# Cross-partition maximum moved from GpSimd to TensorE, with weight preparation batched into groups that share one reduction

A Trainium2 kernel in Tile, reviewed for correctness before it was run.

## The reference

~~~python
import math
import jax, jax.numpy as jnp
from jax import lax
import numpy as np
D_MODEL = 1024
BATCH = 1
SEQ = 2048
DEPTH = 2
MEM_LEN = 256
MIX_W = D_MODEL
GROUP_W = MIX_W // 4
N_FOX_HEADS = 4
N_SB_HEADS = 4
N_MLA_HEADS = 4
N_MEM_HEADS = 4
HEAD_DIM = GROUP_W // 4
MLA_Q_RANK = 256
MLA_KV_RANK = 128
MLA_NOPE = HEAD_DIM
MLA_ROPE = 32
MLA_V = GROUP_W // N_MLA_HEADS
ROPE_THETA = 10000.0
BLOCK_Q = 128
LN_EPS = 1e-5
RMS_EPS = 1e-6
FOX_FORGET_BIAS_INIT = 3.0
DEEPNORM_ALPHA = (2 * DEPTH) ** 0.25
DEEPNORM_BETA = (8 * DEPTH) ** -0.25
SPLIT_SIZES = (GROUP_W, GROUP_W, GROUP_W, N_FOX_HEADS,
               GROUP_W, GROUP_W, GROUP_W,
               MLA_Q_RANK, MLA_KV_RANK, MLA_ROPE,
               GROUP_W,
               MIX_W)
IN_COLS = sum(SPLIT_SIZES)
kernel_name = 'hybrid_fox_stickbreak_mla_memory_deepnorm'
def _layer_norm(x, g, b):
    xf = x.astype(jnp.float32)
    mu = jnp.mean(xf, axis=-1, keepdims=True)
    var = jnp.mean(jnp.square(xf - mu), axis=-1, keepdims=True)
    y = (xf - mu) * lax.rsqrt(var + LN_EPS) * g.astype(jnp.float32) + b.astype(jnp.float32)
    return y.astype(x.dtype)
def _rms_norm(x, g):
    xf = x.astype(jnp.float32)
    y = xf * lax.rsqrt(jnp.mean(jnp.square(xf), axis=-1, keepdims=True) + RMS_EPS)
    return (y * g.astype(jnp.float32)).astype(x.dtype)
def _heads(t, n):
    b, s, _ = t.shape
    return t.reshape(b, s, n, -1).transpose(0, 2, 1, 3)
def _merge(t):
    b, h, s, d = t.shape
    return t.transpose(0, 2, 1, 3).reshape(b, s, h * d)
def _rope(x, positions):
    half = x.shape[-1] // 2
    inv_freq = ROPE_THETA ** (-jnp.arange(half, dtype=jnp.float32) / half)
    ang = positions.astype(jnp.float32)[:, None] * inv_freq[None, :]
    ang = ang.reshape((ang.shape[0],) + (1,) * (x.ndim - 3) + (half,))
    cos, sin = jnp.cos(ang), jnp.sin(ang)
    xf = x.astype(jnp.float32)
    x1, x2 = xf[..., :half], xf[..., half:]
    return jnp.concatenate([x1 * cos - x2 * sin, x1 * sin + x2 * cos], axis=-1).astype(x.dtype)
def _sweep_query_blocks(block_fn, per_query):
    b, h, s = per_query[0].shape[:3]
    nb = s // BLOCK_Q
    blocks = tuple(jnp.moveaxis(a.reshape((b, h, nb, BLOCK_Q) + a.shape[3:]), 2, 0) for a in per_query)
    out = lax.map(lambda args: block_fn(args[0], *args[1:]), (jnp.arange(nb),) + blocks)
    out = jnp.moveaxis(out, 0, 2)
    return out.reshape(b, h, s, out.shape[-1])
def _causal_softmax_attention(q, k, v, scale, log_forget_cum=None):
    key_pos = jnp.arange(k.shape[2])
    def block(i, qb, *fq):
        q_pos = i * BLOCK_Q + jnp.arange(BLOCK_Q)
        logits = jnp.einsum('bhqd,bhkd->bhqk', qb, k).astype(jnp.float32) * scale
        if log_forget_cum is not None:
            logits = logits + fq[0][..., :, None] - log_forget_cum[:, :, None, :]
        mask = key_pos[None, :] <= q_pos[:, None]
        probs = jax.nn.softmax(jnp.where(mask, logits, -jnp.inf), axis=-1)
        return jnp.einsum('bhqk,bhkd->bhqd', probs.astype(v.dtype), v)
    per_query = (q,) if log_forget_cum is None else (q, log_forget_cum)
    return _sweep_query_blocks(block, per_query)
def _stick_breaking_attention(q, k, v, scale):
    key_pos = jnp.arange(k.shape[2])
    def block(i, qb):
        q_pos = i * BLOCK_Q + jnp.arange(BLOCK_Q)
        valid = key_pos[None, :] < q_pos[:, None]
        z = jnp.einsum('bhqd,bhkd->bhqk', qb, k).astype(jnp.float32) * scale
        log_keep = jnp.where(valid, jax.nn.log_sigmoid(-z), 0.0)
        log_tail = lax.cumsum(log_keep, axis=3, reverse=True) - log_keep
        w = jnp.where(valid, jnp.exp(jax.nn.log_sigmoid(z) + log_tail), 0.0)
        return jnp.einsum('bhqk,bhkd->bhqd', w.astype(v.dtype), v)
    return _sweep_query_blocks(block, (q,))
def setup_inputs(seed: int = 0) -> dict:
    key = jax.random.key(seed)
    ks = jax.random.split(key, 18)
    f32 = jnp.float32
    nrm = lambda k, shape: jax.random.normal(k, shape, f32)
    return {
        'x': nrm(ks[0], (BATCH, SEQ, D_MODEL)),
        'mem': nrm(ks[1], (BATCH, MEM_LEN, D_MODEL)),
        'ln_in_g': 1.0 + 0.02 * nrm(ks[2], (D_MODEL,)),
        'ln_in_b': 0.02 * nrm(ks[3], (D_MODEL,)),
        'mem_ln_g': 1.0 + 0.02 * nrm(ks[4], (D_MODEL,)),
        'mem_ln_b': 0.02 * nrm(ks[5], (D_MODEL,)),
        'w_in': nrm(ks[6], (DEPTH, D_MODEL, IN_COLS)) * D_MODEL ** -0.5,
        'b_forget': FOX_FORGET_BIAS_INIT + 0.1 * nrm(ks[7], (DEPTH, N_FOX_HEADS)),
        'mla_q_norm_g': 1.0 + 0.02 * nrm(ks[8], (DEPTH, MLA_Q_RANK)),
        'w_mla_q_up': nrm(ks[9], (DEPTH, MLA_Q_RANK, N_MLA_HEADS * (MLA_NOPE + MLA_ROPE))) * MLA_Q_RANK ** -0.5,
        'mla_kv_norm_g': 1.0 + 0.02 * nrm(ks[10], (DEPTH, MLA_KV_RANK)),
        'w_mla_kv_up': nrm(ks[11], (DEPTH, MLA_KV_RANK, N_MLA_HEADS * (MLA_NOPE + MLA_V))) * MLA_KV_RANK ** -0.5,
        'w_mem_kv': nrm(ks[12], (DEPTH, D_MODEL, 2 * GROUP_W)) * D_MODEL ** -0.5,
        'w_out': nrm(ks[13], (DEPTH, MIX_W, D_MODEL)) * (MIX_W ** -0.5 * DEEPNORM_BETA),
        'ln_g': 1.0 + 0.02 * nrm(ks[14], (DEPTH, D_MODEL)),
        'ln_b': 0.02 * nrm(ks[15], (DEPTH, D_MODEL)),
    }
def reference(x, mem, ln_in_g, ln_in_b, mem_ln_g, mem_ln_b, w_in, b_forget,
              mla_q_norm_g, w_mla_q_up, mla_kv_norm_g, w_mla_kv_up, w_mem_kv,
              w_out, ln_g, ln_b):
    b, s, _ = x.shape
    positions = jnp.arange(s)
    offsets = [int(o) for o in np.cumsum(SPLIT_SIZES)[:-1]]
    head_scale = HEAD_DIM ** -0.5
    mla_scale = (MLA_NOPE + MLA_ROPE) ** -0.5
    h_res = _layer_norm(x, ln_in_g, ln_in_b)
    mem_n = _layer_norm(mem, mem_ln_g, mem_ln_b)
    for l in range(DEPTH):
        proj = jnp.einsum('bsd,dc->bsc', h_res, w_in[l])
        (fq, fk, fv, f_logit, sq, sk, sv, c_q, c_kv, k_rot, mq, gate) = jnp.split(proj, offsets, axis=-1)
        log_f = jax.nn.log_sigmoid((f_logit + b_forget[l]).astype(jnp.float32))
        f_cum = jnp.cumsum(log_f, axis=1).transpose(0, 2, 1)
        out_fox = _causal_softmax_attention(_heads(fq, N_FOX_HEADS), _heads(fk, N_FOX_HEADS),
                                            _heads(fv, N_FOX_HEADS), head_scale, f_cum)
        out_sb = _stick_breaking_attention(_heads(sq, N_SB_HEADS), _heads(sk, N_SB_HEADS),
                                           _heads(sv, N_SB_HEADS), head_scale)
        q_mla = jnp.einsum('bsr,rc->bsc', _rms_norm(c_q, mla_q_norm_g[l]), w_mla_q_up[l])
        q_mla = q_mla.reshape(b, s, N_MLA_HEADS, MLA_NOPE + MLA_ROPE)
        q_full = jnp.concatenate([q_mla[..., :MLA_NOPE], _rope(q_mla[..., MLA_NOPE:], positions)], axis=-1)
        kv_mla = jnp.einsum('bsr,rc->bsc', _rms_norm(c_kv, mla_kv_norm_g[l]), w_mla_kv_up[l])
        kv_mla = kv_mla.reshape(b, s, N_MLA_HEADS, MLA_NOPE + MLA_V)
        k_rope = jnp.broadcast_to(_rope(k_rot, positions)[:, :, None, :], (b, s, N_MLA_HEADS, MLA_ROPE))
        k_full = jnp.concatenate([kv_mla[..., :MLA_NOPE], k_rope], axis=-1)
        v_mla = kv_mla[..., MLA_NOPE:]
        out_mla = _causal_softmax_attention(q_full.transpose(0, 2, 1, 3), k_full.transpose(0, 2, 1, 3),
                                            v_mla.transpose(0, 2, 1, 3), mla_scale)
        mkv = jnp.einsum('bmd,dc->bmc', mem_n, w_mem_kv[l])
        mk, mv = _heads(mkv[..., :GROUP_W], N_MEM_HEADS), _heads(mkv[..., GROUP_W:], N_MEM_HEADS)
        mem_logits = jnp.einsum('bhsd,bhmd->bhsm', _heads(mq, N_MEM_HEADS), mk).astype(jnp.float32) * head_scale
        mem_p = jax.nn.softmax(mem_logits, axis=-1)
        out_mem = jnp.einsum('bhsm,bhmd->bhsd', mem_p.astype(mv.dtype), mv)
        mixed = jnp.concatenate([_merge(out_fox), _merge(out_sb), _merge(out_mla), _merge(out_mem)], axis=-1)
        y = jnp.einsum('bsc,cd->bsd', mixed * jax.nn.silu(gate), w_out[l])
        h_res = _layer_norm(DEEPNORM_ALPHA * h_res + y, ln_g[l], ln_b[l])
    return h_res
_drawn_inputs = setup_inputs
def setup_inputs(seed=0):
    import zlib
    import numpy as np
    out = dict(_drawn_inputs(seed))
    spreads = {}
    factors = {'mem': 3.798,
     'ln_in_g': 2.77,
     'ln_in_b': 2.906,
     'mem_ln_g': 8.0,
     'mem_ln_b': 8.0,
     'b_forget': 64.0,
     'mla_q_norm_g': 8.0,
     'w_mla_q_up': 3.846,
     'mla_kv_norm_g': 8.0,
     'w_mla_kv_up': 3.198,
     'w_mem_kv': 3.494}
    for name, (base, spread) in spreads.items():
        noise = np.random.default_rng([zlib.crc32(name.encode()), seed]).standard_normal(out[name].shape)
        drawn = base * np.exp(spread * noise) if base else spread * noise
        out[name] = __import__('jax').numpy.asarray(drawn.astype(out[name].dtype))
    for name, factor in factors.items():
        out[name] = (out[name] * factor).astype(out[name].dtype)
    return out
~~~

## The kernel before

This version passed the check below.

Parts that the change does not touch are left out, as marked.

~~~python
import math
from contextlib import ExitStack
import concourse.bass as bass
import concourse.tile as tile
from concourse import bass_isa, mybir
from concourse.masks import make_identity
from concourse._compat import with_exitstack
F16 = mybir.dt.float16
BF16 = mybir.dt.bfloat16
F32 = mybir.dt.float32
I32 = mybir.dt.int32
AF = mybir.ActivationFunctionType
ALU = mybir.AluOpType
AX = mybir.AxisListType
D = 1024
S = 2048
DEPTH = 2
MEM = 256
P = 128
KC = D // P
NT = S // P
NCH = S // 512
LN_EPS = 1e-5
RMS_EPS = 1e-6
ALPHA = (2 * DEPTH) ** 0.25
HEAD_SCALE = 0.125
MLA_SCALE = 96.0 ** -0.5
EXPM = 0x7F800000
NEG = -1.0e38
C_Q = {"fox": 0, "sb": 772, "mem": 1956}
C_K = {"fox": 256, "sb": 1028}
C_V = {"fox": 512, "sb": 1284}
C_F, C_CQ, C_KR, C_G = 768, 1540, 1924, 2212
E20 = 2.0 ** -20
LEAST = 2.0 ** -103
NSC = 240
TOP = 2.0 ** 15
LN_TOP = 15.0 * math.log(2.0)
AHEAD = [9, 9, 9, 9, 9, 9, 9, 9]
MEM_AT = 1
SCORE_AHEAD = {"fox": 60}
PLAN = [['lat'], ['fox0'], ['fox1'], ['mla0'], ['mla1'], ['sb0'], ['sb1'], ['mem0', 'mem1']]
KCOF = {"fox": 0, "sb": 2, "mla": 4, "mem": 6}
@with_exitstack
def hybrid_kernel(ctx: ExitStack, tc: tile.TileContext, x, mem, ln_in_g, ln_in_b, mem_ln_g, mem_ln_b,
                  w_in, b_forget, mla_q_norm_g, w_mla_q_up, mla_kv_norm_g, w_mla_kv_up, w_mem_kv,
                  w_out, ln_g, ln_b, cos_t, sin_t, cs_d, out):
    nc = tc.nc
# ... lines 49 to 51 left out
    def pool(name, bufs, space=None):
        if space is None:
            return ctx.enter_context(tc.tile_pool(name=name, bufs=bufs))
        return ctx.enter_context(tc.tile_pool(name=name, bufs=bufs, space=space))
    cp = pool("cp", 1)
    hp = pool("hp", NCH)
    kp = pool("kp", 5)
# ... lines 59 to 61 left out
    rawp = pool("rawp", 5)
    wp = pool("wp", 5)
    ptp = pool("ptp", 2)
    sbp = pool("sbp", 10)
    phl = pool("phl", 3)
    gp = pool("gp", 2)
    op = pool("op", 1)
    smp = pool("smp", 12)
    sm2 = pool("sm2", 2)
    scp = pool("scp", 1)
    ps_s = pool("ps_s", 4, bass.MemoryType.PSUM)
    ps_o = pool("ps_o", 2, bass.MemoryType.PSUM)
    ps_p = pool("ps_p", 2, bass.MemoryType.PSUM)
    dr = pool("dr", 1, bass.MemoryType.DRAM)
    V, A, G, T = nc.vector, nc.scalar, nc.gpsimd, nc.tensor
    dma = nc.sync.dma_start
    dmaT = nc.sync.dma_start_transpose
    uid = [0]
    def nm(s):
        uid[0] += 1
        return f"{s}_{uid[0]}"
    id_bf = cp.tile([P, P], BF16, name="id_bf")
    make_identity(nc, id_bf)
    id_f = cp.tile([P, P], F32, name="id_f")
    make_identity(nc, id_f)
    masks = {}
    for kind, base in (("c", 0), ("s", -1)):
        m = cp.tile([P, P], BF16, name="mask_" + kind)
        G.memset(m, 0.0)
        G.affine_select(m, m, pattern=[[-1, P]], compare_op=ALU.is_ge, fill=NEG, base=base, channel_multiplier=1)
        masks[kind] = m
    sc_all = scp.tile([P, NSC], F32, name="sc_all")
    sc_at = [0]
    def sc_tile(n=1):
        sc_at[0] += n
        assert sc_at[0] <= NSC
        return sc_all[:, sc_at[0] - n:sc_at[0]]
    def pow2(bound, n=1):
        s, u = sc_tile(n), sc_tile(n)
        V.tensor_scalar(s.bitcast(I32), bound.bitcast(I32), EXPM, EXPM, op0=ALU.bitwise_and, op1=ALU.bitwise_xor)
        V.tensor_scalar(u.bitcast(I32), bound.bitcast(I32), EXPM, None, op0=ALU.bitwise_and)
        V.tensor_scalar(u, u, 0.5, None, op0=ALU.mult)
        return s, u
    def to_bound(m):
        V.tensor_scalar(m, m, 2.0 ** -13, LEAST, op0=ALU.mult, op1=ALU.max)
    def absmax(dst, src):
        V.tensor_reduce(dst, src, axis=AX.X, op=ALU.max, apply_absolute_value=True)
    def allmax(m, n):
        r = smp.tile([P, 8], F32, name=nm("am"), tag="am", bufs=4)
        G.partition_all_reduce(r[:, :n], m[:, :n], P, bass_isa.ReduceOp.max)
        return r
    def split(hi, lo, src, s, eng=0):
        A.activation(hi, src, AF.Copy, scale=s)
        V.scalar_tensor_tensor(lo, src, s, hi, op0=ALU.mult, op1=ALU.subtract)
    def raw_tile():
        return rawp.tile([P, 512], F32, name=nm("raw"), tag="raw")
    def wprep(srcs, dst=None):
        raws, res = [], []
        m = smp.tile([P, 8], F32, name=nm("wm"), tag="wm", bufs=4)
        n = 2 * len(srcs)
        G.memset(m[:, n:n + 1], 2.0 ** -90)
        for j, src in enumerate(srcs):
            for a in range(2):
                r = raw_tile()
                dma(r.rearrange("p (k n) -> p k n", n=P), src[a * 512:(a + 1) * 512].rearrange("(k p) n -> p k n", p=P))
                absmax(m[:, 2 * j + a:2 * j + a + 1], r)
                raws.append(r)
        V.tensor_scalar(m[:, :n + 1], m[:, :n + 1], 2.0 ** -13, None, op0=ALU.mult, op1=ALU.max, accum_out=m[:, 7:8])
        b = allmax(m[:, 7:8], 1)
        s, u = pow2(b[:, 0:1])
        for j in range(len(srcs)):
            if dst is None:
                w = wp.tile([P, 2, KC, P], F16, name=nm("w"), tag="w")
                res.append(w)
            for a in range(2):
                rv = raws[2 * j + a].rearrange("p (k n) -> p k n", n=P)
                if dst is None:
                    split(w[:, 0, a * 4:a * 4 + 4], w[:, 1, a * 4:a * 4 + 4], rv, s)
                else:
                    his, los = dst(j, 0, a), dst(j, 1, a)
                    n = 4 // len(his)
                    for i in range(len(his)):
                        split(his[i], los[i], rv[:, i * n:(i + 1) * n], s)
        return res, s, u
    def bound_gb(g, b, f):
        m = smp.tile([P, 8], F32, name=nm("gb"), tag="gb", bufs=4)
        absmax(m[:, 0:1], g)
        if b is None:
            V.tensor_scalar(m[:, 2:3], m[:, 0:1], f * 2.0 ** -13, LEAST, op0=ALU.mult, op1=ALU.max)
        else:
            absmax(m[:, 1:2], b)
            V.tensor_scalar(m[:, 2:3], m[:, 0:1], m[:, 1:2], f, op0=ALU.add, op1=ALU.mult)
            to_bound(m[:, 2:3])
        return pow2(m[:, 2:3])
    def rsqrt(v, n, pool=False):
        y = smp.tile([P, 8], F32, name=nm("ry"), tag="ry", bufs=4)[:, :n]
        t = smp.tile([P, 8], F32, name=nm("rt"), tag="rt", bufs=4)[:, :n]
# ... lines 159 to 169 left out
    def granule(name, shape=(P, 1024), dt=F32):
        return sbp.tile(list(shape), dt, name=nm(name), tag="sb")
    def load_gb(g, b, scaled=True):
        t = [granule("gb"), granule("gb")]
        for a, row in zip(t, (g, b)):
# ... lines 175 to 181 left out
    def layer_norm(xs, gb, spread=(), pool=False):
        n = len(xs)
        mv = smp.tile([P, 2, 4], F32, name=nm("mv"), tag="mv", bufs=4)
        for t, xt in enumerate(xs):
            st = sm2.tile([P, 2, 6], F32, name=nm("bst"), tag="bst")
# ... lines 187 to 191 left out
        rsqrt(mv[:, 1, :n], n, pool)
        for t, xt in enumerate(xs):
            V.scalar_tensor_tensor(xt, xt, mv[:, 0, t:t + 1], gb[0], op0=ALU.subtract, op1=ALU.mult)
            if t in spread:
                A.activation(xt, xt, AF.Copy, scale=mv[:, 1, t:t + 1])
                G.tensor_tensor(xt, xt, gb[1], op=ALU.add)
            else:
                V.scalar_tensor_tensor(xt, xt, mv[:, 1, t:t + 1], gb[1], op0=ALU.mult, op1=ALU.add)
    def to_T(xt, dst, pool_lo):
        hi, lo, both = hl_tile(D)
        A.copy(hi, xt)
        (G if pool_lo else V).tensor_tensor(lo, xt, hi, op=ALU.subtract)
        dmaT(dst, both)
    def mm3(ps, lw, rw, first=True, last=True):
        n = len(lw)
        for k in range(n):
# ... lines 208 to 210 left out
            T.matmul(ps, ll, rh, start=False, stop=(last and k == n - 1))
    def stack(ps, s, dst, n=512):
        for h in range(2):
            src = ps[h * 64:(h + 1) * 64, :n]
            sh = s if isinstance(s, float) else s[h * 64:(h + 1) * 64]
            A.activation(dst[0:64, h, :n], src, AF.Copy, scale=sh)
            V.scalar_tensor_tensor(dst[64:128, h, :n], src, sh, dst[0:64, h, :n], op0=ALU.mult, op1=ALU.subtract)
    def q_stack(ps, s, dst):
        stack(ps, s, dst[:, :, 0])
        dma(dst[0:64, :, 1], dst[64:128, :, 0])
# ... lines 221 to 223 left out
    memTd = dr.tile([P, 2, KC, MEM], F16, name="memTd")
    def mem_prologue():
# ... lines 226 to 230 left out
        mt2 = ptp.tile([P, 2, KC, MEM], F16, name=nm("memT"), tag="pt")
# ... lines 232 to 237 left out
    def s_tile():
        return ps_s.tile([P, 512], F32, name=nm("s"), tag="s")
# ... lines 240 to 265 left out
    def hl_tile(n):
        t = phl.tile([P, 2048], F16, name=nm("hl"), tag="phl")
# ... lines 268 to 270 left out
    def softmax_tile(kind, h, i, j, qs, ks, qr, kr, fb, sc, nsc, su):
        sm = smp.tile([P, 8], F32, name=nm("sm"), tag="sm", bufs=12)
# ... lines 273 to 302 left out
    def stick_tile(h, i, j, qs, ks, sc, nsc):
        carry = [None]
        def half(b, pt):
# ... lines 306 to 314 left out
            if b:
                ct = smp.tile([P, 8], F32, name=nm("cy"), tag="cy", bufs=8)
# ... lines 317 to 323 left out
    def gate_sig(w, u, c, hops_c):
        ps = ps_s.tile([P, 512], F32, name=nm("pg"), tag="s")
        mm3(ps, wops(w), hops_c)
        sg = gp.tile([P, 512], F32, name=nm("sg"), tag="sg")
# ... lines 328 to 330 left out
    def gate_tanh(w, u2, c, hops_c):
        ps = ps_s.tile([P, 512], F32, name=nm("pg"), tag="s")
        mm3(ps, wops(w), hops_c)
        sg = gp.tile([P, 512], F32, name=nm("sg"), tag="sg")
# ... lines 335 to 337 left out
    def norm_gate(sg, su, nb):
# ... lines 339 to 341 left out
        rx = stp.tile([P, 4, 2, 64], F32, name=nm("rx"), tag="hilo")
        A.activation(rx, su[:, 0].rearrange("p (h t o) -> p t h o", h=2, o=1).broadcast_to([P, 4, 2, 64]),
                     AF.Copy, scale=2.0 ** -36)
        rb = ps_o.tile([P, 512], F32, name=nm("rb"), tag="o")
# ... lines 346 to 348 left out
    def half_sum(o, og, h):
        own, other = (o[h * 64:(h + 1) * 64], o[64 - h * 64:128 - h * 64])
        dst = og[h * 64:(h + 1) * 64]
        A.copy(dst, other)
        V.tensor_tensor(dst, own, dst, op=ALU.add)
    def emit_g(og, sg, dst):
        G.tensor_tensor(og, og, sg, op=ALU.mult)
        for u in range(2):
            src = og[:, u * 256:(u + 1) * 256]
            gh = op.tile([P, 2, 256], F16, name=nm("gh"), tag="gh")
            A.copy(gh[:, 0], src)
            G.tensor_tensor(gh[:, 1], src, gh[:, 0], op=ALU.subtract)
            dma(dst[:, :, u * 256:(u + 1) * 256], gh)
    def layer(l, hT, s_h, u_h, ah):
        gd = dr.tile([KC, P, 2, S], F16, name=f"gd{l}")
        fds = dr.tile([2, 2, S], F32, name=f"fds{l}")
        ctd = dr.tile([NCH, P, 3, 2, 512], F16, name=f"ctd{l}")
        krd = dr.tile([P, NT, P], F16, name=f"krd{l}")
        fd = dr.tile([4, S], F32, name=f"fd{l}")
        fld = dr.tile([4, S], F32, name=f"fld{l}")
        U_G = sc_tile(8)
        W = w_in[l]
        info = {}
        def hops(c, kcs=range(KC)):
            return [(hT[c][:, 0, k, :], hT[c][:, 1, k, :]) for k in kcs]
        def htile(c, t):
            return [(hT[c][:, 0, k, t * P:(t + 1) * P], hT[c][:, 1, k, t * P:(t + 1) * P]) for k in range(KC)]
        def S_of(s, u, s_x, u_x):
            S_, U_ = sc_tile(), sc_tile()
# ... lines 378 to 380 left out
        def latent():
            gqk = raw_tile()[:, :384]
            dma(gqk[:, 0:256], mla_q_norm_g[l].partition_broadcast(P))
            dma(gqk[:, 256:384], mla_kv_norm_g[l].partition_broadcast(P))
# ... lines 385 to 389 left out
            for k in range(0, KC, 2):
                for a in range(2):
                    if k < 4:
                        if k % 4 == 0:
                            w4 = wp.tile([P, 4, 512], F16, name=nm("w"), tag="w")
                            for i in range(0, 4, 2):
                                wl[k + i, a] = w4[:, i:i + 2, :420]
                    else:
                        w2 = (kp, vp)[a].tile([P, 2, 512], F16, name=nm("w"), tag="kv"[a])
                        wl[k, a] = w2[:, :, :420]
            def lat_w(o):
                return lambda j, a, b: [wl[k, a][:, :, o + j * P:o + (j + 1) * P] for k in range(4 * b, 4 * b + 4, 2)]
            _, s1, u1 = wprep([W[:, C_CQ:C_CQ + P], W[:, C_CQ + P:C_CQ + 2 * P]], lat_w(0))
            _, s3, u3 = wprep([W[:, C_CQ + 2 * P:C_CQ + 3 * P]], lat_w(256))
            rawt = raw_tile()[:, :288].rearrange("p (k n) -> p k n", n=36)
            dma(rawt[:, :, 0:32], W[:, C_KR:C_KR + 32].rearrange("(k p) n -> p k n", p=P))
            dma(rawt[:, :, 32:36], W[:, C_F:C_F + 4].rearrange("(k p) n -> p k n", p=P))
            m = smp.tile([P, 8], F32, name=nm("wm"), tag="wm", bufs=4)
            absmax(m[:, 0:1], rawt.rearrange("p k n -> p (k n)"))
            to_bound(m[:, 0:1])
            b = allmax(m, 1)
            s4, u4 = pow2(b[:, 0:1])
            for k in range(0, KC, 2):
                split(wl[k, 0][:, :, 384:420], wl[k, 1][:, :, 384:420], rawt[:, k:k + 2], s4)
            lops = [tuple(wl[k - k % 2, a][:, k % 2] for a in range(2)) for k in range(KC)]
            uu = sc_tile(2)
            V.tensor_scalar(uu[:, 0:1], u1, u_h, None, op0=ALU.mult)
            V.tensor_scalar(uu[:, 1:2], u3, u_h, None, op0=ALU.mult)
            S_kr, U_kr = S_of(s4, u4, s_h, u_h)
            u_f = sc_tile()
            V.tensor_scalar(u_f, u4, u_h, None, op0=ALU.mult)
            info["lat"] = (s_cq, u_cq, s_ck, u_ck, S_kr, U_kr)
            yield
            for c in range(NCH):
                raws = [granule("craw", (P, 2, 384)) for _ in range(2)]
                raw = [raws[t // 2][:, t % 2] for t in range(4)]
                kf = op.tile([P, 4, 36], F32, name=nm("kf"), tag="kf", bufs=2)
                ss = smp.tile([P, 8], F32, name=nm("ss"), tag="ss", bufs=4)
                for t in range(4):
                    ps = ps_s.tile([P, 512], F32, name=nm("pl"), tag="s")
                    for o, e in (((0, 256), (256, 420)) if l == 0 and c == 0 else ((0, 420),)):
                        mm3(ps[:, o:e], htile(c, t), [(a[:, o:e], b2[:, o:e]) for a, b2 in lops])
                    A.copy(raw[t], ps[:, :384])
                    A.copy(kf[:, t], ps[:, 384:420])
                    junk = stp.tile([P, 256], F32, name=nm("junk"), tag="hilo")
                    A.activation(junk, ps[:, 0:256], AF.Square, scale=uu[:, 0:1], accum_out=ss[:, 2 * t:2 * t + 1])
                    A.activation(junk[:, :128], ps[:, 256:384], AF.Square, scale=uu[:, 1:2],
                                 accum_out=ss[:, 2 * t + 1:2 * t + 2])
                ssv = ss.rearrange("p (t a) -> p a t", a=2)
                V.tensor_scalar(ssv[:, 0], ssv[:, 0], 1.0 / 256, RMS_EPS, op0=ALU.mult, op1=ALU.add)
                V.tensor_scalar(ssv[:, 1], ssv[:, 1], 1.0 / 128, RMS_EPS, op0=ALU.mult, op1=ALU.add)
                rsqrt(ss, 8)
                V.tensor_scalar(ssv[:, 0], ssv[:, 0], uu[:, 0:1], None, op0=ALU.mult)
                V.tensor_scalar(ssv[:, 1], ssv[:, 1], uu[:, 1:2], None, op0=ALU.mult)
                cT = ptp.tile([P, 3, 2, 512], F16, name=nm("cT"), tag="pt")
                for t in range(4):
                    V.scalar_tensor_tensor(raw[t][:, 0:256], raw[t][:, 0:256], ss[:, 2 * t:2 * t + 1],
                                           gqk[:, 0:256], op0=ALU.mult, op1=ALU.mult)
                    V.scalar_tensor_tensor(raw[t][:, 256:384], raw[t][:, 256:384], ss[:, 2 * t + 1:2 * t + 2],
                                           gqk[:, 256:384], op0=ALU.mult, op1=ALU.mult)
                    hl = phl.tile([P, 3, 2, P], F16, name=nm("chl"), tag="phl")
                    rv = raw[t].rearrange("p (b n) -> p b n", b=3)
                    A.copy(hl[:, :, 0], rv)
                    V.tensor_tensor(hl[:, :, 1], rv, hl[:, :, 0], op=ALU.subtract)
                    dmaT(cT.rearrange("p b a s -> p (b a) s")[:, :, t * P:(t + 1) * P],
                         hl.rearrange("p b a n -> p (b a n)"))
                dma(ctd[c], cT)
                kt = phl.tile([P, 4, P], F16, name=nm("krt"), tag="phl")
                x1, x2 = kf[:, :, 0:16], kf[:, :, 16:32]
                cst = op.tile([P, 2, 4, 16], F32, name=nm("cst"), tag="gh")
# ... lines 460 to 462 left out
                rt = stp.tile([P, 4, 4, 16], F32, name=nm("rrt"), tag="hilo")
# ... lines 464 to 474 left out
                krT = phl.tile([P, 4, P], F16, name=nm("krT"), tag="phl")
                dmaT(krT, kt.rearrange("p t d -> p (t d)"))
                dma(krd[:, 4 * c:4 * c + 4], krT)
                pf = ps_s.tile([P, 512], F32, name=nm("pf"), tag="s")
                for t in range(4):
                    T.transpose(pf[0:4, t * P:(t + 1) * P], kf[:, t, 32:36], id_f)
                fl = stp.tile([4, 512], F32, name=nm("fl"), tag="hilo")
# ... lines 482 to 484 left out
        def mla_up(p):
            s_cq, u_cq, s_ck, u_ck, S_kr, U_kr = info["lat"]
            rq = raw_tile()[:, :384].rearrange("p (k h d) -> p k h d", k=2, h=2)
            dma(rq.rearrange("p k h d -> p k (h d)"),
                w_mla_q_up[l][:, p * 192:(p + 1) * 192].rearrange("(k p) n -> p k n", p=P))
            rk = raw_tile()[:, :256].rearrange("p (h t d) -> p h t d", h=2, t=2)
            dma(rk.rearrange("p h t d -> p (h t d)"), w_mla_kv_up[l][:, p * 256:(p + 1) * 256])
            m = smp.tile([P, 8], F32, name=nm("wm"), tag="wm", bufs=4)
            absmax(m[:, 0:1], rq.rearrange("p k h d -> p (k h d)"))
            absmax(m[:, 1:2], rk.rearrange("p h t d -> p (h t d)"))
            to_bound(m[:, 0:2])
            b = allmax(m, 2)
            ss, us = pow2(b[:, 0:2], 2)
            w = wp.tile([P, 2048], F16, name=nm("w"), tag="w")
            wq = w[:, 0:1024].rearrange("p (a k n) -> p a k n", a=2, k=2)
            wk = w[:, 1024:1536].rearrange("p (a t n) -> p a t n", a=2, t=2)
            for lo, hi, at, d in ((0, 64, 0, 64), (64, 96, 128, 32), (80, 96, 192, 32), (64, 80, 208, 32)):
                n = hi - lo
                for k in range(2):
                    o = at - 192 if at >= 192 else 0
                    base = min(at, 192)
                    dst = [wq[:, a, k, base:base + 2 * d].rearrange("p (h d) -> p h d", h=2)[:, :, o:o + n] for a in range(2)]
                    split(dst[0], dst[1], rq[:, k, :, lo:hi], ss[:, 0:1])
            for t in range(2):
                dst = [wk[:, a, t].rearrange("p (h d) -> p h d", h=2) for a in range(2)]
                split(dst[0], dst[1], rk[:, :, t], ss[:, 1:2])
            S_q, U_q = S_of(ss[:, 0:1], us[:, 0:1], s_cq, u_cq)
            S_k, U_k = S_of(ss[:, 1:2], us[:, 1:2], s_ck, u_ck)
            a_n, a_r, sc, nsc = (sc_tile() for _ in range(4))
            V.tensor_scalar(a_n, S_kr, U_k, 1.0, op0=ALU.mult, op1=ALU.min)
            V.tensor_scalar(a_n, a_n, E20, None, op0=ALU.mult)
            V.tensor_scalar(a_r, S_k, U_kr, 1.0, op0=ALU.mult, op1=ALU.min)
            V.tensor_scalar(a_r, a_r, E20, None, op0=ALU.mult)
            V.tensor_tensor(sc, U_k, U_kr, op=ALU.max)
            V.tensor_scalar(sc, sc, U_q, MLA_SCALE, op0=ALU.mult, op1=ALU.mult)
            return wq, wk, a_n, a_r, sc, nsc, U_k
        def mla_chunk(c, wq, wk, a_n, a_r, qs):
            cT = []
            for b in range(3):
                t = raw_tile().bitcast(F16).rearrange("p (a s) -> p a s", a=2)
                dma(t, ctd[c, :, b])
                cT.append((t[:, 0], t[:, 1]))
            ps = ps_p.tile([P, 512], F32, name=nm("pk"), tag="p")
            mm3(ps, [(wk[:, 0, 0], wk[:, 1, 0])], cT[2:])
            kst = kp.tile([P, 2, 512], F16, name=nm("k"), tag="k")
            stack(ps, E20, kst)
            ps = ps_p.tile([P, 512], F32, name=nm("pq"), tag="p")
            mm3(ps, [(wq[:, 0, k, 0:128], wq[:, 1, k, 0:128]) for k in range(2)], cT[:2])
            q_stack(ps, a_n, qs)
            cs = raw_tile()
            dma(cs, cs_d[:, c * 512:(c + 1) * 512])
            ps = ps_p.tile([P, 512], F32, name=nm("pr"), tag="p")
            mm3(ps, [(wq[:, 0, k, 128:256], wq[:, 1, k, 128:256]) for k in range(2)], cT[:2])
            V.tensor_tensor(cs, ps, cs, op=ALU.mult)
            rr = stp.tile([64, 512], F32, name=nm("rr"), tag="hilo")
            V.tensor_tensor(rr, cs[0:64], cs[64:128], op=ALU.add)
            qr = wp.tile([P, 2, 512], F16, name=nm("qr"), tag="w")
            for h in range(2):
                src = rr[h * 32:(h + 1) * 32]
                A.activation(qr[0:32, h], src, AF.Copy, scale=a_r[h * 32:(h + 1) * 32])
                V.scalar_tensor_tensor(qr[32:64, h], src, a_r[h * 32:(h + 1) * 32], qr[0:32, h],
                                       op0=ALU.mult, op1=ALU.subtract)
            dma(qr[64:128], qr[0:64])
            ps = ps_p.tile([P, 512], F32, name=nm("pv"), tag="p")
            for t in range(4):
                mm3(ps[:, t * P:(t + 1) * P], [tuple(x[:, t * P:(t + 1) * P] for x in cT[2])],
                    [(wk[:, 0, 1], wk[:, 1, 1])])
            return kst, qr, v_evac(ps)
        def v_evac(ps):
            vt = vp.tile([P, 4, 2, P], F16, name=nm("v"), tag="v")
            src = ps.rearrange("p (a d) -> p a d", d=64)
            dv = vt.rearrange("p t h d -> p (t h) d")
            A.activation(dv[:, :, 0:64], src, AF.Copy, scale=E20)
            V.scalar_tensor_tensor(dv[:, :, 64:128], src, E20, dv[:, :, 0:64], op0=ALU.mult, op1=ALU.subtract)
            return vt
        def forget():
            f_all = ptp.tile([4, S], F32, name=nm("fall"), tag="pt")
            dma(f_all, fld)
            bf = scp.tile([4, 1], F32, name=nm("bf"), tag=nm("bf"))
            dma(bf, b_forget[l].rearrange("(h o) -> h o", o=1))
            A.activation(f_all, f_all, AF.Identity, bias=bf)
            t = ptp.tile([4, S], F32, name=nm("ft"), tag="pt")
# ... lines 567 to 572 left out
        U_V = [None] * KC
        u_g8 = sc_tile(8)
        pending = []
        def flush():
            while pending:
                pending.pop(0)()
        def gate_w(kc):
            (w,), s, u = wprep([W[:, C_G + kc * P:C_G + (kc + 1) * P]])
            V.tensor_scalar(u_g8[:, kc:kc + 1], u, u_h, None, op0=ALU.mult)
            u2 = sc_tile()
            V.tensor_scalar(u2, u_g8[:, kc:kc + 1], 0.5, None, op0=ALU.mult)
            return w, u2
        def pair(kind, p):
            kc = KCOF[kind] + p
            ks, vs = [], []
            kr = None
            if kind == "mla":
                wq, wk, a_n, a_r, sc, nsc, U_v = mla_up(p)
                kr = granule("kr", (P, NT, P), F16)
                dma(kr, krd)
            else:
                (wq,), sq, uq = wprep([W[:, C_Q[kind] + p * P:C_Q[kind] + (p + 1) * P]])
                S_q, U_q = S_of(sq, uq, s_h, u_h)
                if kind == "mem":
                    (wk,), sk, uk = wprep([w_mem_kv[l][:, p * P:(p + 1) * P]])
                    (wv,), sv, uv = wprep([w_mem_kv[l][:, 256 + p * P:256 + (p + 1) * P]])
                    sx, ux = mem_su
                else:
                    (wk,), sk, uk = wprep([W[:, C_K[kind] + p * P:C_K[kind] + (p + 1) * P]])
                    (wv,), sv, uv = wprep([W[:, C_V[kind] + p * P:C_V[kind] + (p + 1) * P]])
                    sx, ux = s_h, u_h
                S_k, U_k = S_of(sk, uk, sx, ux)
                S_v, U_v = S_of(sv, uv, sx, ux)
                sc, nsc = sc_tile(), sc_tile()
                V.tensor_scalar(sc, U_q, U_k, HEAD_SCALE, op0=ALU.mult, op1=ALU.mult)
            V.tensor_scalar(nsc, sc, -1.0, None, op0=ALU.mult)
            U_V[kc] = U_v
            if kind == "fox":
                isc = sc_tile()
                V.tensor_scalar(isc, S_q, S_k, -8.0, op0=ALU.mult, op1=ALU.mult)
                if p == 0:
                    forget()
                f2 = stp.tile([32, P], F32, name=nm("f2"), tag="hilo")
# ... lines 616 to 618 left out
            if kind == "mem":
                mT = [granule("memT", (P, KC, MEM), F16) for _ in range(2)]
                for a in range(2):
                    dma(mT[a], memTd[:, a])
                mo = [(mT[0][:, k], mT[1][:, k]) for k in range(KC)]
                ps = ps_s.tile([P, 512], F32, name=nm("pk"), tag="s")
                mm3(ps[:, :MEM], wops(wk), mo)
                km = kp.tile([P, 2, 512], F16, name=nm("k"), tag="k")
                stack(ps, E20, km, MEM)
                vm = vp.tile([P, 4, 2, P], F16, name=nm("v"), tag="v")
                ps = ps_s.tile([P, 512], F32, name=nm("pv"), tag="s")
                for t in range(2):
                    mm3(ps[:, t * P:(t + 1) * P], [(a[:, t * P:(t + 1) * P], b[:, t * P:(t + 1) * P]) for a, b in mo], wops(wv))
                src = ps[:, :256].rearrange("p (a d) -> p a d", d=64)
                dv = vm.rearrange("p t h d -> p (t h) d")[:, 0:4]
                A.activation(dv[:, :, 0:64], src, AF.Copy, scale=E20)
                V.scalar_tensor_tensor(dv[:, :, 64:128], src, E20, dv[:, :, 0:64], op0=ALU.mult, op1=ALU.subtract)
            wg, u2 = gate_w(kc)
            yield
            for c in range(NCH):
                qs = qp.tile([P, 2, 2, 512], F16, name=nm("q"), tag="q")
                qr = None
                if kind == "mla":
                    kst, qr, vt = mla_chunk(c, wq, wk, a_n, a_r, qs)
                    ks.append(kst)
                    vs.append(vt)
                else:
                    if kind != "mem":
                        ps = ps_p.tile([P, 512], F32, name=nm("pk"), tag="p")
                        mm3(ps, wops(wk), hops(c))
                        kst = kp.tile([P, 2, 512], F16, name=nm("k"), tag="k")
                        stack(ps, E20, kst)
                        ks.append(kst)
                    ps = ps_p.tile([P, 512], F32, name=nm("pq"), tag="p")
                    mm3(ps, wops(wq), hops(c))
                    q_stack(ps, E20, qs)
                    if kind != "mem":
                        ps = ps_p.tile([P, 512], F32, name=nm("pv"), tag="p")
                        for t in range(4):
                            mm3(ps[:, t * P:(t + 1) * P], htile(c, t), wops(wv))
                        vs.append(v_evac(ps))
                if kind == "sb":
                    sg = gate_sig(wg, u_g8[:, kc:kc + 1], c, hops(c))
                else:
                    sg = gate_tanh(wg, u2, c, hops(c))
                flush()
                og = op.tile([P, 512], F32, name=nm("og"), tag="og")
                su = None
                if kind != "sb":
                    su = smp.tile([P, 2, 8], F32, name=nm("su"), tag="su", bufs=4)
                for h in range(2):
                    o = ps_o.tile([P, 512], F32, name=nm("o"), tag="o")
                    if kind == "mem":
                        sm = sm2.tile([P, 8], F32, name=nm("smm"), tag="smm")
# ... lines 673 to 678 left out
                        for u in range(2):
                            psv = pss[u].rearrange("p (j k) -> p j k", j=2)
                            V.tensor_reduce(sm[:, 2 * u:2 * u + 2], psv, axis=AX.X, op=ALU.max)
                            V.tensor_scalar(sm[:, 4 + 2 * u:6 + 2 * u], sm[:, 2 * u:2 * u + 2], nsc, LN_TOP,
                                            op0=ALU.mult, op1=ALU.add)
# ... lines 684 to 686 left out
                        hl = phl.tile([P, 2, 4, MEM], F16, name=nm("hl"), tag="phl")
# ... lines 688 to 703 left out
                    for g in (2 * c, 2 * c + 1):
                        nb = (2 * g + 1) // 8 + 1
                        halves = []
                        for j in range(2):
                            i = 2 * g + j
                            if kind == "sb":
                                halves.append(stick_tile(h, i, j, qs, ks, sc, nsc))
                            else:
                                halves.append(softmax_tile(kind, h, i, j, qs, ks, qr, kr, fb, sc, nsc, su))
                        nk = 2 * g + 2
                        oc = (g % 2) * 256
                        bs = list(range(nb - 1, -1, -1)) if kind == "sb" else list(range(nb))
                        seq = []
                        for b in bs:
                            kk = range(8 * b, min(nk, 8 * b + 8))
                            seq.append([(1, k) for k in kk] + [(0, k) for k in kk])
                        full = (0, 8 * bs[0])
                        seq[0].remove(full)
                        seq[0].insert(0, full)
                        total, n = sum(len(q) for q in seq), 0
                        for b, sq in zip(bs, seq):
                            pt = ptp.tile([P, 32, P], F16, name=nm("pt"), tag="pt")
                            kb = [min(8, 2 * g + 1 + j - 8 * b) for j in range(2)]
                            for f in halves:
                                f(b, pt)
                            for a, k in sq:
                                j0 = 0 if k <= 2 * g else 1
                                r0, r1 = (64 * (k % 2), 64 * (k % 2) + 64) if a else (0, 128)
                                n += 1
                                T.matmul(o[r0:r1, oc + j0 * P:oc + 256], vs[k // 4][:, k % 4, h, 0:r1 - r0],
# ... lines 734 to 736 left out
                def epilogue(c=c, og=og, sg=sg, su=su):
                    if su is not None:
                        norm_gate(sg, su, 2 if kind != "mem" and c >= 2 else 1)
                    emit_g(og, sg, gd[kc, :, :, c * 512:(c + 1) * 512])
                pending.append(epilogue)
                yield
        def out_proj():
            mx = smp.tile([P, 2, 8], F32, name=nm("wmx"), tag="wmx", bufs=1)
            for k in range(KC):
                for a in range(2):
                    r = raw_tile()
                    dma(r, w_out[l][k * P:(k + 1) * P, a * 512:(a + 1) * 512])
                    absmax(mx[:, a, k:k + 1], r)
            V.tensor_tensor(mx[:, 0], mx[:, 0], mx[:, 1], op=ALU.max)
            yield
            for kc in range(KC):
                V.tensor_scalar(U_G[:, kc:kc + 1], U_V[kc], u_g8[:, kc:kc + 1], 2.0 ** 35, op0=ALU.mult, op1=ALU.mult)
            V.tensor_tensor(mx[:, 0], mx[:, 0], U_G, op=ALU.mult)
            V.tensor_reduce(mx[:, 1, 0:1], mx[:, 0], axis=AX.X, op=ALU.max)
            to_bound(mx[:, 1, 0:1])
            b = allmax(mx[:, 1], 1)
            s_o, u_o = pow2(b[:, 0:1])
            fk = sc_tile(8)
            V.tensor_scalar(fk, U_G, s_o, None, op0=ALU.mult)
            wo = []
            for k in range(KC):
                if k < 4:
                    if k % 2 == 0:
                        w2 = ptp.tile([P, 2, 2, D], F16, name=nm("wo"), tag="pt")
                    w = w2[:, k % 2]
                else:
                    w = granule("wo", (P, 2, D), F16)
                for a in range(2):
                    r = raw_tile()
                    dma(r, w_out[l][k * P:(k + 1) * P, a * 512:(a + 1) * 512])
                    split(w[:, 0, a * 512:(a + 1) * 512], w[:, 1, a * 512:(a + 1) * 512], r, fk[:, k:k + 1])
                wo.append(w)
            last = l == DEPTH - 1
            if last:
                gb = load_gb(ln_g[l], ln_b[l], False)[0]
                info["out"] = None
            else:
# ... lines 779 to 784 left out
                ahn = dr.tile([S, D], F32, name=f"ah{l + 1}")
                info["out"] = (hTn, s_n, u_n, ahn)
            yield
            def load_gc(c2):
                gc = []
                for a in range(2):
                    for u in range(2):
                        t = (kp, vp)[u].tile([P, 4, 256], F16, name=nm("gc"), tag="kv"[u])
                        dma(t, gd[u * 4:u * 4 + 4, :, a, c2 * 256:(c2 + 1) * 256].rearrange("k p t -> p k t"))
                        gc.append(t)
                return gc[:2], gc[2:]
            for c2 in range(NT // 2):
                gc, ys = load_gc(c2), []
                for t in range(2):
# ... lines 799 to 801 left out
                    for n in range(2):
                        ps = s_tile()
                        for k in range(KC):
                            for a, b2 in ((0, 0), (0, 1), (1, 0)):
                                T.matmul(ps, gc[a][k // 4][:, k % 4, t * P:(t + 1) * P],
# ... lines 807 to 858 left out
    def start_h(yt, tt, hTn, pool_lo=False):
        c, j = tt // 4, tt % 4
        if j == 0:
            hTn[c] = hp.tile([P, 2, KC, 512], F16, name=nm("hT"), tag="hT")
# ... lines 863 to 870 left out
    ah = dr.tile([S, D], F32, name="ah0")
# ... lines 872 to 888 left out
_INS = ['x', 'mem', 'ln_in_g', 'ln_in_b', 'mem_ln_g', 'mem_ln_b', 'w_in', 'b_forget', 'mla_q_norm_g',
        'w_mla_q_up', 'mla_kv_norm_g', 'w_mla_kv_up', 'w_mem_kv', 'w_out', 'ln_g', 'ln_b']
_OUTS = [((1, 2048, 1024), 'float32')]
# ... lines 892 to 902 left out
def kernel(**inputs):
# ... lines 904 to 912 left out
    for name, a in named:
        arrays[name] = a
        args.append(nc.dram_tensor(name, a.shape, _mybir.dt.from_np(a.dtype), kind="ExternalInput").ap())
    for i, (shape, dtype) in enumerate(_OUTS):
        dt = _mybir.dt.from_np(_np.dtype(dtype))
        args.append(nc.dram_tensor(f"out_{i}_dram", shape, dt, kind="ExternalOutput").ap())
# ... lines 919 to 924 left out
~~~

## The change

The weight scales need a maximum over all 128 partitions, and only its exponent matters. The new `allmax` keeps the exponent bits, transposes the high bf16 halves with an identity matmul, takes the maximum along the free axis, and broadcasts it back with a ones-by-diagonal matmul, so the slow GpSimd all-reduce disappears. `wprep` now takes several weight groups, plus an optional extra bound, and sends their bounds through one such reduction. Query and key, then value and gate, are prepared together, while each group keeps its own scale.

~~~diff
--- before.py
+++ after.py
@@ -1,9 +1,9 @@
 import math
 from contextlib import ExitStack
 import concourse.bass as bass
 import concourse.tile as tile
-from concourse import bass_isa, mybir
+from concourse import mybir
 from concourse.masks import make_identity
 from concourse._compat import with_exitstack
 F16 = mybir.dt.float16
 BF16 = mybir.dt.bfloat16
@@ -81,8 +81,10 @@
         uid[0] += 1
         return f"{s}_{uid[0]}"
     id_bf = cp.tile([P, P], BF16, name="id_bf")
     make_identity(nc, id_bf)
+    ones_bf = cp.tile([8, P], BF16, name="ones_bf")
+    G.memset(ones_bf, 1.0)
     id_f = cp.tile([P, P], F32, name="id_f")
     make_identity(nc, id_f)
     masks = {}
     for kind, base in (("c", 0), ("s", -1)):
@@ -106,44 +108,65 @@
         V.tensor_scalar(m, m, 2.0 ** -13, LEAST, op0=ALU.mult, op1=ALU.max)
     def absmax(dst, src):
         V.tensor_reduce(dst, src, axis=AX.X, op=ALU.max, apply_absolute_value=True)
     def allmax(m, n):
-        r = smp.tile([P, 8], F32, name=nm("am"), tag="am", bufs=4)
-        G.partition_all_reduce(r[:, :n], m[:, :n], P, bass_isa.ReduceOp.max)
-        return r
+        e = smp.tile([P, 8], F32, name=nm("am"), tag="am", bufs=4)
+        V.tensor_scalar(e[:, :n].bitcast(I32), m[:, :n].bitcast(I32), EXPM, None, op0=ALU.bitwise_and)
+        ps = ps_p.tile([P, 512], F32, name=nm("pm"), tag="p")
+        T.matmul(ps[0:n, 0:P], e.bitcast(BF16)[:, 1:2 * n:2], id_bf, start=True, stop=True)
+        t = smp.tile([8, 2], F32, name=nm("at"), tag="at", bufs=4)
+        V.tensor_reduce(t[0:n, 0:1], ps[0:n, 0:P], axis=AX.X, op=ALU.max)
+        d = smp.tile([8, 8], BF16, name=nm("ad"), tag="ad", bufs=4)
+        V.tensor_scalar(d[0:n, 0:n], id_bf[0:n, 0:n], t[0:n, 0:1], None, op0=ALU.mult)
+        T.matmul(ps[:, P:P + n], ones_bf[0:n, :], d[0:n, 0:n], start=True, stop=True)
+        return ps[:, P:P + n]
     def split(hi, lo, src, s, eng=0):
         A.activation(hi, src, AF.Copy, scale=s)
         V.scalar_tensor_tensor(lo, src, s, hi, op0=ALU.mult, op1=ALU.subtract)
     def raw_tile():
         return rawp.tile([P, 512], F32, name=nm("raw"), tag="raw")
-    def wprep(srcs, dst=None):
-        raws, res = [], []
+    def wprep(groups, extra=None):
         m = smp.tile([P, 8], F32, name=nm("wm"), tag="wm", bufs=4)
-        n = 2 * len(srcs)
-        G.memset(m[:, n:n + 1], 2.0 ** -90)
-        for j, src in enumerate(srcs):
-            for a in range(2):
-                r = raw_tile()
-                dma(r.rearrange("p (k n) -> p k n", n=P), src[a * 512:(a + 1) * 512].rearrange("(k p) n -> p k n", p=P))
-                absmax(m[:, 2 * j + a:2 * j + a + 1], r)
-                raws.append(r)
-        V.tensor_scalar(m[:, :n + 1], m[:, :n + 1], 2.0 ** -13, None, op0=ALU.mult, op1=ALU.max, accum_out=m[:, 7:8])
-        b = allmax(m[:, 7:8], 1)
-        s, u = pow2(b[:, 0:1])
-        for j in range(len(srcs)):
-            if dst is None:
-                w = wp.tile([P, 2, KC, P], F16, name=nm("w"), tag="w")
-                res.append(w)
-            for a in range(2):
-                rv = raws[2 * j + a].rearrange("p (k n) -> p k n", n=P)
+        t = smp.tile([P, 2], F32, name=nm("wt"), tag="wt", bufs=4)
+        raws, at = [], 0
+        for g, (srcs, _) in enumerate(groups):
+            own = []
+            for j, src in enumerate(srcs):
+                for a in range(2):
+                    r = raw_tile()
+                    dma(r.rearrange("p (k n) -> p k n", n=P), src[a * 512:(a + 1) * 512].rearrange("(k p) n -> p k n", p=P))
+                    absmax(m[:, at:at + 1], r)
+                    at += 1
+                    own.append(r)
+            n = 2 * len(srcs)
+            V.tensor_reduce(t[:, g:g + 1], m[:, at - n:at], axis=AX.X, op=ALU.max)
+            raws.append(own)
+        n = len(groups)
+        if extra:
+            extra(t[:, n:n + 1])
+            n += 1
+        to_bound(t[:, :n])
+        ss, us = pow2(allmax(t, n), n)
+        out = []
+        for g, (srcs, dst) in enumerate(groups):
+            res, s = [], ss[:, g:g + 1]
+            for j in range(len(srcs)):
                 if dst is None:
-                    split(w[:, 0, a * 4:a * 4 + 4], w[:, 1, a * 4:a * 4 + 4], rv, s)
-                else:
-                    his, los = dst(j, 0, a), dst(j, 1, a)
-                    n = 4 // len(his)
-                    for i in range(len(his)):
-                        split(his[i], los[i], rv[:, i * n:(i + 1) * n], s)
-        return res, s, u
+                    w = wp.tile([P, 2, KC, P], F16, name=nm("w"), tag="w")
+                    res.append(w)
+                for a in range(2):
+                    rv = raws[g][2 * j + a].rearrange("p (k n) -> p k n", n=P)
+                    if dst is None:
+                        split(w[:, 0, a * 4:a * 4 + 4], w[:, 1, a * 4:a * 4 + 4], rv, s)
+                    else:
+                        his, los = dst(j, 0, a), dst(j, 1, a)
+                        c = 4 // len(his)
+                        for i in range(len(his)):
+                            split(his[i], los[i], rv[:, i * c:(i + 1) * c], s)
+            out.append((res, s, us[:, g:g + 1]))
+        if extra:
+            out.append((ss[:, n - 1:n], us[:, n - 1:n]))
+        return out
     def bound_gb(g, b, f):
         m = smp.tile([P, 8], F32, name=nm("gb"), tag="gb", bufs=4)
         absmax(m[:, 0:1], g)
         if b is None:
@@ -398,18 +421,14 @@
                         w2 = (kp, vp)[a].tile([P, 2, 512], F16, name=nm("w"), tag="kv"[a])
                         wl[k, a] = w2[:, :, :420]
             def lat_w(o):
                 return lambda j, a, b: [wl[k, a][:, :, o + j * P:o + (j + 1) * P] for k in range(4 * b, 4 * b + 4, 2)]
-            _, s1, u1 = wprep([W[:, C_CQ:C_CQ + P], W[:, C_CQ + P:C_CQ + 2 * P]], lat_w(0))
-            _, s3, u3 = wprep([W[:, C_CQ + 2 * P:C_CQ + 3 * P]], lat_w(256))
+            (_, s1, u1), = wprep([([W[:, C_CQ:C_CQ + P], W[:, C_CQ + P:C_CQ + 2 * P]], lat_w(0))])
             rawt = raw_tile()[:, :288].rearrange("p (k n) -> p k n", n=36)
             dma(rawt[:, :, 0:32], W[:, C_KR:C_KR + 32].rearrange("(k p) n -> p k n", p=P))
             dma(rawt[:, :, 32:36], W[:, C_F:C_F + 4].rearrange("(k p) n -> p k n", p=P))
-            m = smp.tile([P, 8], F32, name=nm("wm"), tag="wm", bufs=4)
-            absmax(m[:, 0:1], rawt.rearrange("p k n -> p (k n)"))
-            to_bound(m[:, 0:1])
-            b = allmax(m, 1)
-            s4, u4 = pow2(b[:, 0:1])
+            (_, s3, u3), (s4, u4) = wprep([([W[:, C_CQ + 2 * P:C_CQ + 3 * P]], lat_w(256))],
+                                          lambda b: absmax(b, rawt.rearrange("p k n -> p (k n)")))
             for k in range(0, KC, 2):
                 split(wl[k, 0][:, :, 384:420], wl[k, 1][:, :, 384:420], rawt[:, k:k + 2], s4)
             lops = [tuple(wl[k - k % 2, a][:, k % 2] for a in range(2)) for k in range(KC)]
             uu = sc_tile(2)
@@ -492,10 +511,9 @@
             m = smp.tile([P, 8], F32, name=nm("wm"), tag="wm", bufs=4)
             absmax(m[:, 0:1], rq.rearrange("p k h d -> p (k h d)"))
             absmax(m[:, 1:2], rk.rearrange("p h t d -> p (h t d)"))
             to_bound(m[:, 0:2])
-            b = allmax(m, 2)
-            ss, us = pow2(b[:, 0:2], 2)
+            ss, us = pow2(allmax(m, 2), 2)
             w = wp.tile([P, 2048], F16, name=nm("w"), tag="w")
             wq = w[:, 0:1024].rearrange("p (a k n) -> p a k n", a=2, k=2)
             wk = w[:, 1024:1536].rearrange("p (a t n) -> p a t n", a=2, t=2)
             for lo, hi, at, d in ((0, 64, 0, 64), (64, 96, 128, 32), (80, 96, 192, 32), (64, 80, 208, 32)):
@@ -575,10 +593,12 @@
         pending = []
         def flush():
             while pending:
                 pending.pop(0)()
-        def gate_w(kc):
-            (w,), s, u = wprep([W[:, C_G + kc * P:C_G + (kc + 1) * P]])
+        def gate_src(kc):
+            return [W[:, C_G + kc * P:C_G + (kc + 1) * P]], None
+        def gate_w(kc, made):
+            (w,), s, u = made
             V.tensor_scalar(u_g8[:, kc:kc + 1], u, u_h, None, op0=ALU.mult)
             u2 = sc_tile()
             V.tensor_scalar(u2, u_g8[:, kc:kc + 1], 0.5, None, op0=ALU.mult)
             return w, u2
@@ -587,21 +607,23 @@
             ks, vs = [], []
             kr = None
             if kind == "mla":
                 wq, wk, a_n, a_r, sc, nsc, U_v = mla_up(p)
+                gate_made, = wprep([gate_src(kc)])
                 kr = granule("kr", (P, NT, P), F16)
                 dma(kr, krd)
             else:
-                (wq,), sq, uq = wprep([W[:, C_Q[kind] + p * P:C_Q[kind] + (p + 1) * P]])
-                S_q, U_q = S_of(sq, uq, s_h, u_h)
                 if kind == "mem":
-                    (wk,), sk, uk = wprep([w_mem_kv[l][:, p * P:(p + 1) * P]])
-                    (wv,), sv, uv = wprep([w_mem_kv[l][:, 256 + p * P:256 + (p + 1) * P]])
+                    srck, srcv = w_mem_kv[l][:, p * P:(p + 1) * P], w_mem_kv[l][:, 256 + p * P:256 + (p + 1) * P]
                     sx, ux = mem_su
                 else:
-                    (wk,), sk, uk = wprep([W[:, C_K[kind] + p * P:C_K[kind] + (p + 1) * P]])
-                    (wv,), sv, uv = wprep([W[:, C_V[kind] + p * P:C_V[kind] + (p + 1) * P]])
+                    srck = W[:, C_K[kind] + p * P:C_K[kind] + (p + 1) * P]
+                    srcv = W[:, C_V[kind] + p * P:C_V[kind] + (p + 1) * P]
                     sx, ux = s_h, u_h
+                srcq = W[:, C_Q[kind] + p * P:C_Q[kind] + (p + 1) * P]
+                ((wq,), sq, uq), ((wk,), sk, uk) = wprep([([srcq], None), ([srck], None)])
+                ((wv,), sv, uv), gate_made = wprep([([srcv], None), gate_src(kc)])
+                S_q, U_q = S_of(sq, uq, s_h, u_h)
                 S_k, U_k = S_of(sk, uk, sx, ux)
                 S_v, U_v = S_of(sv, uv, sx, ux)
                 sc, nsc = sc_tile(), sc_tile()
                 V.tensor_scalar(sc, U_q, U_k, HEAD_SCALE, op0=ALU.mult, op1=ALU.mult)
@@ -632,9 +654,9 @@
                 src = ps[:, :256].rearrange("p (a d) -> p a d", d=64)
                 dv = vm.rearrange("p t h d -> p (t h) d")[:, 0:4]
                 A.activation(dv[:, :, 0:64], src, AF.Copy, scale=E20)
                 V.scalar_tensor_tensor(dv[:, :, 64:128], src, E20, dv[:, :, 0:64], op0=ALU.mult, op1=ALU.subtract)
-            wg, u2 = gate_w(kc)
+            wg, u2 = gate_w(kc, gate_made)
             yield
             for c in range(NCH):
                 qs = qp.tile([P, 2, 2, 512], F16, name=nm("q"), tag="q")
                 qr = None
@@ -753,10 +775,9 @@
                 V.tensor_scalar(U_G[:, kc:kc + 1], U_V[kc], u_g8[:, kc:kc + 1], 2.0 ** 35, op0=ALU.mult, op1=ALU.mult)
             V.tensor_tensor(mx[:, 0], mx[:, 0], U_G, op=ALU.mult)
             V.tensor_reduce(mx[:, 1, 0:1], mx[:, 0], axis=AX.X, op=ALU.max)
             to_bound(mx[:, 1, 0:1])
-            b = allmax(mx[:, 1], 1)
-            s_o, u_o = pow2(b[:, 0:1])
+            s_o, u_o = pow2(allmax(mx[:, 1], 1))
             fk = sc_tile(8)
             V.tensor_scalar(fk, U_G, s_o, None, op0=ALU.mult)
             wo = []
             for k in range(KC):
~~~

## The check

The check is the build for the chip, then a run in the instruction-level simulator with its race detector on. The run must end, and the outputs must be finite and agree with the reference within bounds. The ways it can end:

A. it passes
B. a data race: two accesses to the same memory (SBUF, PSUM or DRAM) that nothing orders, a PSUM bank conflict among them
C. a semaphore race: a wait that different increments can meet, or an increment or clear that is not ordered with a wait and can change what the wait sees
D. deadlock or hang: instructions wait on each other for ever, whether the build finds the cycle, the simulator stops, or the run times out
E. NaN or inf turns up in an output or on the way
F. wrong values: finite, but they differ from the reference by more than the check allows
G. a read of memory that was never written or still holds another tile's data, or an access out of bounds
H. the build refuses the kernel: no space, an operand or instruction that the hardware rules do not allow, or a check of the builder such as low-precision accumulation
I. the chip stops the program with an error

## The review, before the run

**Reduction arithmetic.** `e` holds `m & EXPM`, so every value is a pure power of two. Its low 16 bits are zero, and the high half at odd bf16 index is the same number exactly. `e.bitcast(BF16)[:, 1:2 * n:2]` picks n elements, all written.
- The product with `id_bf` adds one term to zeros in fp32, so it is exact. `to_bound` keeps every input at or above 2^-103, a normal bf16.
- The maximum of truncated exponents equals the truncated maximum. `pow2` masks with `EXPM` anyway, so scales match the old ones.
- `d` is the n×n diagonal. `ones_bf[0:n].T @ d` gives `d[j,j]` on all 128 partitions.

**PSUM.** Both matmuls share one bank of a `ps_p` tile. The second has `start=True`, which clears written bits over the bank but not data (the Trainium skill, "PSUM — Partial Sum Buffer"). The first region is already consumed, because `d` depends on `t`, which depends on the reduce. `pow2` reads only `ps[:, P:P + n]`, fully written with M=128. VectorE reads 4-byte words from PSUM and writes SBUF. No GpSimd instruction touches this tile. Tile orders the engines.

**`ps_p` slots (two).** Preparation now takes "p" slots in code order with the projections. A cycle needs a later `allmax` whose raw tiles wait on a `w` slot that only a not-yet-written projection frees.
- `allmax` of value and gate needs four raws, so query and key must be split first, and `wk` may wait for the previous pair's weights.
- That is harmless if preparation is traced after the previous pair's chunk-3 projections.
- The driver is hidden, but the old version constrains it. If sb0 were prepared before mla1's last `qr`, then mla1's two `w` tiles plus sb0's q, k, v would fill five slots and block sb0's gate ahead of `qr`. The old kernel built, and `AHEAD` is uniform.
- `latent` and `out_proj` use `ps_s`, and `forget` reads `fld`, so fox0 follows all of latent.

**`raw` slots (five).**
- First latent call: `gqk` + 4 = 5, as before. Second: `gqk` + `rawt` + 2 = 4.
- Pairs: four at a time. `mla_up` plus gate: 2 + 2.

**`w` slots (five).** The write order q, k, v, gate is unchanged. With both mem pairs live, mem0 q and g plus mem1 q, k, v fill five, so mem1's gate waits for mem1's `wk` or `wv`. Their readers (`km`, `vm`) are now traced after the gate split but need no further `w` tile, so they can be scheduled first.

**Indices and unpacking.** `m` uses at most 4 columns and `t` at most 2, including `extra`. The inner count was renamed `c`, so `n` survives to `ss[:, n - 1:n]`. Every unpack matches `out`. The `sc_tile` total is unchanged, so the `NSC` assert holds. The old 2^-90 · 2^-13 floor equals `LEAST`.

**Operand rules.** The odd bf16 start is 2-byte aligned, which is legal (the Trainium skill, "SBUF — State Buffer"). All small operands start at partition 0. K=1 or 2 and N=1 or 2 are plain matmuls. `d` in bf16 is elementwise, not an accumulation.

**SBUF space.** New cost is 256 B for `ones_bf` plus three small tags of four slots, about 640 B per partition. The visible pools, with a five-slot `vp` assumed, come to roughly 199,000 of about 213,000 B. `qp` and `stp` sit in hidden lines and would probably use most of the rest in 2 KiB steps. About 1.6 KB then remains, less small hidden tags. It probably fits, though not by much.

**Least trust:** slot order on `ps_p` under the hidden driver, and the SBUF margin.

Chances: A 79%, B 1%, C 1%, D 6%, E 1%, F 2%, G 2%, H 7%, I 1%.

Forecast: A

## The result

The version passed the check. It also gave the right result on a Trainium2 chip.

## Which parts matter

Each of these was run through the same check:

- the change without its part at lines 402 to 411 (from `_, s1, u1 = wprep([W[:, C_CQ:C_CQ + P], W[:, C_CQ + P:C_CQ + 2 * P]], `) of the kernel before: was refused by the build ("ValueError: too many values to unpack (expected 2) /   line 861, in layer: coming = start(0) /   line 856, in start: next(g)")

## Why

**Result.** The version passed the check and gave the right result on a Trainium2 chip. No run isolates the points below, so they rest on the code, and every slip is not run unless marked.

**Exponent trick.** `e` keeps only exponent bits, so the low bf16 half of each word is zero and the odd half is the same power of two. `e.bitcast(BF16)[:, 1:2 * n:2]` reads those odd halves. The identity matmul adds one such term to zeros, `d` holds powers of two in bf16, and the ones matmul copies `d[j, j]` to all 128 partitions, so nothing rounds. The largest truncated exponent is the truncated largest value, and `pow2` masks with `EXPM` as before, so the scales do not change. Every caller shown applies `to_bound` first, which keeps the inputs at or above 2^-103.

Starting the slice at 0 would read zeros. `pow2` would then turn exponent field 0 into 255, which is an infinite scale.

**One PSUM bank, two matmuls.** The second matmul reads `d`, `d` reads `t`, and `t` is reduced from `ps[0:n, 0:P]`. The first result is therefore consumed before the second write, and Tile orders the engines.

Both matmuls carry `start=True`. By the Trainium skill, "PSUM — Partial Sum Buffer", such a matmul clears the written bits of its bank only in the 32-partition quadrants it writes. The first output has one or two rows, so it clears quadrant 0 alone. Without `start=True` on the second, partitions 32 to 127 could add onto an earlier tenant's data, because a projection such as `pk` writes the whole bank.

**Raw tiles, five slots.** All raws of one `wprep` call stay live until its `allmax`, because `split` reads them again.
- First latent call: `gqk` plus four is five.
- Second latent call: `gqk`, `rawt` and two are four.
- Pair calls of fox, sb and mem: two sources, four tiles. For mla, `rq` and `rk` plus the gate's two are four.

Putting query, key and value in one call, with `t` widened to three columns, would need six. The sixth load would wait for a slot, the holders would wait for their later splits, and those splits would wait for the `allmax` that needs the sixth. Moving the `rawt` load above the first latent call gives six as well.

**Column counts.** `m` uses at most four of its eight columns and `t` at most two. `m[:, at - n:at]` picks the group's own columns. The count used inside the split loop is `c`, so `n` still names the last column in `ss[:, n - 1:n]`. The `sc_tile` total is unchanged.

**Slots of `ps_p` and `wp`.** `allmax` now shares two "p" slots with the projections. The mem gate's split now stands before the readers of `wk` and `wv` in code. Those readers need no further `w` tile, so they can run first. The passing build shows that no cycle exists in this schedule. The driver lines are left out, so the exact order is not shown.

**The part left out.** With the old latent calls kept, the build stopped with "ValueError: too many values to unpack (expected 2)". The old call passes a list of weight slices, while the new loop unpacks each entry as `(srcs, _)`. That run shows that caller and callee must change together. It says nothing about numerics, banks or slots.

**Not settled.** The SBUF margin, the speed gained, and other values of `AHEAD` or `PLAN` are not shown.

## On a chip

PSUM bits and data left by an earlier kernel on the core could leak into the shared bank if its matmuls lacked `start=True`. Here the code closes that with `start=True` on both matmuls, and the chip run reported above gave the right result. Nothing shown gives the time saved or the behaviour under another schedule.

## The review in hindsight

The forecast of A was right. The deciding steps were the exactness of the odd bf16 half, "The first region is already consumed, because `d` depends on `t`, which depends on the reduce", and the count of raw tiles per call against five slots.

One gap is real. To limit the `ps_p` risk the review wrote "`latent` and `out_proj` use `ps_s`". Both also call `allmax`, `latent` through `wprep` and `out_proj` directly, so both now take "p" slots. The diff shows this at `ps = ps_p.tile([P, 512], F32, name=nm("pm"), tag="p")`. The conclusion survives, but that line does not exclude those callers from a slot cycle.

The SBUF sum was honestly marked as an estimate, since three pools (`vp`, `qp` and `stp`) sit in lines left out. The argument that the old kernel built and that `AHEAD` is uniform was only indirect, because the old `allmax` took no PSUM slot. The build settled what that argument could not.

## What to carry to other kernels

When several preparations are merged under one reduction, count the input tiles that stay live until the reduction ends, add the other live tiles of the same tag, and compare that with the tag's slots. When a helper moves to another engine, list every caller that now takes slots from the new pool. When two accumulation groups share a PSUM bank and a quadrant and each uses the start flag, check that each group's first write carries the flag for all the quadrants the group covers, and that the first accumulation is finished before the second write, and its result read too if the second write overwrites it. When a helper's argument shape changes, convert every call with it: the run with the old latent calls was refused by the build.
